# A change to a kernel

A Trainium2 kernel in raw Bass. Each change is traced through the code before it is run; then its result is given, and at the end why.

## The inputs

From the reference program:

~~~python
D_MODEL = 1024
BATCH = 1
SEQ = 512
DEPTH = 1
ATT_GROUPS = ((128, 1), (512, 4), (2048, 16))
ATT_HEADS_PER_GROUP = 4
ATT_HEADS = ATT_HEADS_PER_GROUP * len(ATT_GROUPS)
ATT_HEAD_DIM = 128
ATT_BLOCK = 128
ATT_W = ATT_HEADS * ATT_HEAD_DIM
ATT_OUT_W = ATT_HEADS_PER_GROUP * ATT_HEAD_DIM
RET_HEADS = 4
RET_QK_DIM = D_MODEL // RET_HEADS
RET_V_DIM = 2 * D_MODEL // RET_HEADS
RET_QK_W = RET_HEADS * RET_QK_DIM
RET_V_W = RET_HEADS * RET_V_DIM
RET_CHUNK = 128
D_FF = 4 * D_MODEL
IN_SPLITS = (ATT_W, ATT_W, ATT_W, RET_QK_W, RET_QK_W, RET_V_W, RET_V_W, D_MODEL, D_MODEL)
IN_W = sum(IN_SPLITS)
EPS = 1e-6
DEPTH_2 = 2
N_A_LAYERS = DEPTH_2 // 2
N_B_LAYERS = DEPTH_2 - N_A_LAYERS
EXPAND = 2
CONV_D = EXPAND * D_MODEL
CONV_WIDTH = 3
N_HEADS = 16
HEAD_DIM = D_MODEL // N_HEADS
N_KV_GROUPS = 4
HEADS_PER_GROUP = N_HEADS // N_KV_GROUPS
ATTN_D = N_HEADS * HEAD_DIM
KV_D = N_KV_GROUPS * HEAD_DIM
N_BRANCH = 3
N_KV_STREAMS = 6
ROT_DIM = HEAD_DIM // 4
N_LOCAL = 2
def setup_inputs(seed=0):
    out = dict(first_inputs(seed))
    for name, value in second_inputs(seed + 1).items():
        if name != "x":
            out[name + "_2"] = value
    return out
def setup_inputs(seed=0):
    import zlib
    import numpy as np
    out = dict(_drawn_inputs(seed))
    spreads = {}
    factors = {'norm1_g': 2.975,
     'q_norm_g': 8.0,
     'k_norm_g': 8.0,
     'ret_gn_g': 7.076,
     'ret_gn_b': 7.146,
     'norm2_g': 2.84,
     'a_norm_2': 21.392,
     'kv_norm_2': 64.0,
     'cmp_pos_k_2': 64.0,
     'cmp_w1_k_2': 27.696,
     'cmp_w2_k_2': 28.568,
     'cmp_pos_v_2': 124.109,
     'b_norm_2': 64.0,
     'final_norm_2': 162.093,
     'w_kv_2': 3.305,
     'cmp_w1_v_2': 8.0,
     'cmp_w2_v_2': 6.757,
     'b_w_in_2': 3.22,
     'b_w_out_2': 3.173}
    for name, (base, spread) in spreads.items():
        noise = np.random.default_rng([zlib.crc32(name.encode()), seed]).standard_normal(out[name].shape)
        drawn = base * np.exp(spread * noise) if base else spread * noise
        out[name] = jnp.asarray(drawn.astype(out[name].dtype))
    for name, factor in factors.items():
        out[name] = (out[name] * factor).astype(out[name].dtype)
    return out
~~~

## The kernel

This version passes the check below. Parts that the changes do not touch are left out, as marked.

~~~python
from contextlib import ExitStack
import numpy as np
import concourse.bass as bass
from concourse import mybir
F32 = mybir.dt.float32
F32R = mybir.dt.float32r
BF16 = mybir.dt.bfloat16
ALU = mybir.AluOpType
ACT = mybir.ActivationFunctionType
AX = mybir.AxisListType.X
S = 512
D = 1024
EPS = 1e-6
BIG = 1e30
NRAW = 3
NSPLIT = 2
TURN = (1, 4, 4)
ATT_SCALE = 128 ** -0.5
NSA_SCALE = 64 ** -0.5
VECS = {}
_at = 0
for _name, _n in (("norm1_g", 8), ("norm2_g", 8), ("a_norm_2", 8), ("kv_norm_2", 8), ("b_norm_2", 8),
                  ("q_norm_g", 12), ("k_norm_g", 12), ("ret_gn_g", 16), ("ret_gn_b", 16), ("a_conv_w_2", 48),
                  ("cmp_pos_k_2", 32), ("cmp_pos_v_2", 32)):
    VECS[_name] = (_at, _at + _n)
    _at += _n
NVEC = _at
def constants():
    f = np.float32
    i = np.arange(128)
    ident = np.eye(128, dtype=f)
    base = np.concatenate([ident, np.ones((128, 128), f)], 1)
    d = (i[:, None] - i[None, :]).astype(f)
    cur = np.where(d >= 0, d, f(BIG)).astype(f)
    prev = np.where(d <= 0, d + 128, f(BIG)).astype(f)
    none = np.full((128, 128), BIG, f)
    d2 = np.where((d >= 0) & (i[:, None] % 4 == i[None, :] % 4), d * 4, f(BIG)).astype(f)
# ... lines 38 to 44 stand in the diff
    pick, spread = pick.reshape(128, 48), spread.reshape(128, 512)
    dist = np.concatenate([none, cur, prev, cur, prev, cur, np.where(d >= 0, d * 4, f(BIG)).astype(f), d2, pick, spread], 1).astype(f)
    dec = []
    q = np.arange(S)
    for h in range(4):
        lg = np.log(f(1.0) - f(2.0) ** f(-5.0 - h)).astype(f)
        df = (q[None, :] - i[:, None]).astype(f)
        dec.append(np.where(df >= 0, np.exp(lg * np.maximum(df, 0)) / 16, 0).astype(f))
    dec = np.concatenate(dec, 1).astype(f)
    inv = (f(500000.0) ** (-np.arange(0, 16, 2, dtype=f) / f(16))).astype(f)
    ang = (np.arange(S, dtype=f)[None, :] * inv[:, None]).astype(f)
    cos, sin = np.ones((128, S), f), np.zeros((128, S), f)
    rot = np.zeros((128, 128), f)
    for b in (0, 64):
        cos[b:b + 8] = np.cos(ang)
        cos[b + 8:b + 16] = np.cos(ang)
        sin[b:b + 8] = -np.sin(ang)
        sin[b + 8:b + 16] = np.sin(ang)
        for x in range(8):
            rot[b + x + 8, b + x] = 1
            rot[b + x, b + x + 8] = 1
    causal = np.where(d >= 0, 0, -BIG).astype(f)
    ends = np.arange(32) * 16 + 31
    cm = []
    for qb in range(4):
        ok = (ends[None, :] <= (qb * 128 + i)[:, None]) & (np.arange(32) < 31)[None, :]
        cm.append(np.where(ok, 0, -BIG).astype(f))
        if qb == 0:
            keep = ok.astype(f)
    nsa = np.concatenate([rot, cos, sin, causal] + cm + [keep], 1).astype(f)
    return {"c_base": base, "c_dist": dist, "c_dec": dec, "c_nsa": nsa}
CHUNKS = []
TILES = {}
ORDER = []
def rows_of(w, r0, K, c0, C):
    return w[r0:r0 + K * 128, c0:c0 + C].rearrange("(k p) c -> p k c", p=128)
def chunk(name, matrix, r0, K, c0, C, kind="split"):
    CHUNKS.append((name, matrix, r0, K, c0, C, kind))
def col(key, name, c0, K, xs, freed):
    TILES[key] = ("col", (name,), c0, 128, K, xs, freed)
def rows(key, matrix, r0, c0, xs, freed, form="row", kind="split"):
    names = [(*key, half) for half in range(2)]
    for half in range(2):
        chunk(names[half], matrix, r0 + half * 512, 4, c0, 512, kind)
    for b in range(4):
        TILES[(*key, b)] = (form, tuple(names), b, 512, 8, xs, freed)
def lay_out():
    for g in range(3):
        for part, off in (("q", 0), ("k", 1536), ("v", 3072)):
            rows((part, g), "w_in", 0, off + g * 512, ("x", 0), "out_a" if part == "v" else "out_d",
                 "turned" if g else "row")
    def ret_qk(h):
# ... lines 97 to 251 left out
def make_order():
# ... lines 253 to 261 left out
    for g in range(3):
# ... lines 263 to 269 left out
        for h in range(4):
            for what in ("scores", "probs", "values"):
                extra.append((at + ATT[what, g, h], (what, g * 4 + h)))
    extra += [(at + ATT["log"], ("mix_log",)), (at + ATT["lse"], ("mix_turn",)), (at + ATT["pick"], ("mix_pick",))]
# ... lines 274 to 343 left out
    for r in range(len(UNITS) + LAG + 1):
# ... lines 345 to 354 left out
        if 0 <= r - 1 < len(UNITS):
            o.append(("rate", r - 1))
# ... lines 357 to 389 left out
ATT = {("norm", "q", 0, 0): 26, ("turn", "q", 0, 0): 39, ("norm", "q", 0, 1): 27, ("turn", "q", 0, 1): 46,
# ... lines 391 to 393 left out
       ("scores", 0, 0): 15, ("probs", 0, 0): 38, ("values", 0, 0): 45, ("scores", 0, 1): 24,
       ("probs", 0, 1): 39, ("values", 0, 1): 62, ("scores", 0, 2): 55, ("probs", 0, 2): 71,
       ("values", 0, 2): 76, ("scores", 0, 3): 75, ("probs", 0, 3): 92, ("values", 0, 3): 101,
# ... lines 397 to 400 left out
       ("scores", 1, 0): 21, ("probs", 1, 0): 31, ("values", 1, 0): 36, ("scores", 1, 1): 24,
       ("probs", 1, 1): 34, ("values", 1, 1): 53, ("scores", 1, 2): 42, ("probs", 1, 2): 65,
       ("values", 1, 2): 81, ("scores", 1, 3): 76, ("probs", 1, 3): 93, ("values", 1, 3): 95,
# ... lines 404 to 407 left out
       ("scores", 2, 0): 11, ("probs", 2, 0): 22, ("values", 2, 0): 37, ("scores", 2, 1): 13,
       ("probs", 2, 1): 36, ("values", 2, 1): 50, ("scores", 2, 2): 36, ("probs", 2, 2): 42,
       ("values", 2, 2): 62, ("scores", 2, 3): 38, ("probs", 2, 3): 53, ("values", 2, 3): 63, "log": 68,
# ... lines 411 to 465 left out
    def tell(self, name, *key, by=1):
        self.count[name] = self.count.get(name, 0) + by
        self.at[name, *key] = self.count[name]
        self.newest = name, self.count[name]
        return self.sem(name), by
    def told(self, name, *key):
        return self.sem(name), self.at[name, *key] if self.counted else 1
# ... lines 473 to 475 left out
        name, value = self.at["end", phase, engine] if self.counted else (next(iter(self.sems)), 1)
# ... lines 477 to 481 left out
    def wait_ge(self, sem, value):
        if self.passed.get(id(sem), 0) < value:
            self.passed[id(sem)] = value
            if self.e is not None:
                self.e.wait_ge(sem, value)
class Counted:
    def then_inc(self, sem, by):
        return self
class Counter:
    def nothing(self, *args, **kw):
        return Counted()
    wait_ge = matmul = transpose = activation = copy = tensor_copy = tensor_tensor = tensor_scalar = nothing
    scalar_tensor_tensor = tensor_reduce = reciprocal = memset = bn_stats = bn_aggr = dma_start = nop = nothing
class Ring:
    def __init__(self, numbers, held):
        self.numbers, self.held, self.n, self.got = numbers, held, 0, {}
    def take(self, key, leaves):
        b = self.numbers[self.n % len(self.numbers)]
        self.n += 1
        self.got[key] = b
        before = self.held.get(b)
        self.held[b] = leaves
        return b, before
def build(nc, a, out):
    with ExitStack() as ctx:
        program(nc, ctx, a, out)
def program(nc, ctx, a, out):
    S_ = Signals(nc, ctx)
    tell, told, ended = S_.tell, S_.told, S_.ended
    def sb(name, shape, dt=F32, c=ctx):
        return c.enter_context(nc.sbuf_tensor(name, shape, dt))
    banks = [ctx.enter_context(nc.psum_tensor(f"bank{i}", [128, 512], F32)) for i in range(8)]
    base = sb("base", [128, 256])
    ident, ones = base[:, 0:128], base[:, 128:256]
    vec = sb("vec", [128, NVEC])
    eps = sb("eps", [128, 1])
    rs = sb("rs", [128, S])
    xh = sb("xh", [128, 8, S], F32R)
    xl = sb("xl", [128, 8, S], F32R)
    raw = [sb(f"raw{i}", [128, 2048]) for i in range(NRAW)]
    wh = [sb(f"wh{i}", [128, 2048], F32R) for i in range(NSPLIT)]
    wl = [sb(f"wl{i}", [128, 2048], F32R) for i in range(NSPLIT)]
    tmp = [sb(f"tmp{i}", [128, S]) for i in range(4)]
    tmp45 = sb("tmp4", [128, 2, S])
    tmp += [tmp45[:, 0, :], tmp45[:, 1, :]]
    early = ExitStack()
    xT = sb("xT", [128, 8, S], F32, early)
    def v_(name, j=None):
        lo, hi = VECS[name]
        return vec[:, lo:hi] if j is None else vec[:, lo + j:lo + j + 1]
    with ExitStack() as ph:
        xn = sb("xn", [128, 4, D], F32, ph)
        xs = sb("xs", [128, 4, D], F32, ph)
        xr = sb("xr", [128, 4, 4], F32, ph)
    with ExitStack() as top:
        oa = sb("oa", [128, 4, S], F32, top)
        yb = sb("yb", [128, 8, S], F32, top)
        qk = [sb(f"qk{i}", [128, S], F32, top) for i in range(8)]
        with ExitStack() as mid:
            vN = [sb(f"vN{i}", [128, 4, S], F32, mid) for i in range(2)]
# ... lines 542 to 547 stand in the diff
                qn = sb("qn", [128, 4, S], F32, ph)
                qs = sb("qs", [128, 4, 12], F32, ph)
            with ExitStack() as ph:
                dec = sb("dec", [128, S], F32, ph)
                rsT = [sb(f"rsT{kb}", [128, S - 128 * kb], F32, ph) for kb in range(4)]
                oN = sb("roN", [128, 4, S], F32, ph)
                orh = sb("orh", [128, 4, S], F32R, ph)
                orl = sb("orl", [128, 4, S], F32R, ph)
                bn = sb("bn", [128, 4, 12], F32, ph)
        with ExitStack() as ph:
            oah = sb("oah", [128, 4, S], F32R, ph)
            oal = sb("oal", [128, 4, S], F32R, ph)
            yh = sb("yh", [128, 8, S], F32R, ph)
            yl = sb("yl", [128, 8, S], F32R, ph)
    with ExitStack() as ph:
        hh = sb("hh", [128, 16, S], F32R, ph)
        hl = sb("hl", [128, 16, S], F32R, ph)
    with ExitStack() as ph:
        cyh = sb("cyh", [128, 16, S], F32R, ph)
        cyl = sb("cyl", [128, 16, S], F32R, ph)
        vp = [sb(f"vp{i}", [128, S + 2], F32, ph) for i in range(2)]
        rs2 = sb("rs2", [128, S], F32, ph)
    ph3 = ExitStack()
    oT = sb("oT", [128, 8, S], F32, ph3)
    nqr = [sb(f"nqr{p}", [128, 4, S], F32, ph3) for p in range(2)]
    with ExitStack() as ph:
        nqu = [sb(f"nqu{p}", [128, 4, S], F32, ph) for p in range(2)]
    pcs = [sb(f"pc{p}", [128, 2, 2, S], F32R, ph3) for p in range(2)]
    with ExitStack() as ph:
        cb = sb("cb", [128, 256], BF16, ph)
        cm = sb("cm", [128, 160], F32, ph)
        kcT = sb("kcT", [128, 2, 32], F32, ph)
        vc = sb("vc", [128, 4, 128], F32R, ph)
        ksT = sb("ksT", [128, 2, 2, S], F32, ph)
        v2 = sb("v2", [128, 4, 8, 128], F32R, ph)
        zx = sb("zx", [128, 2, S], F32, ph)
        with ExitStack() as ph2:
            cn = sb("cn", [128, 1280], F32, ph2)
            w2 = sb("w2", [128, 2, 2, 64], F32, ph2)
            rsn = sb("rsn", [128, 4], F32, ph2)
            hid = [sb(f"hid{n}", [128, 2, 2, 2, 32], F32, ph2) for n in range(2)]
        with ExitStack() as ph4:
            th2 = sb("th2", [128, 2 * S], F32R, ph4)
            tl2 = sb("tl2", [128, 2 * S], F32R, ph4)
    fg = sb("fg", [128, D], F32, ph3)
    ph3.close()
    early.close()
# ... lines 595 to 601 stand in the diff
    rot, cos, sin, causal = cn[:, 0:128], cn[:, 128:640], cn[:, 640:1152], cn[:, 1152:1280]
    cmask, keep = cm[:, 0:128], cm[:, 128:160]
    gts = rs[:, 0:192].rearrange("p (b h c) -> p b h c", b=4, h=16)
    sl = [rs[:, 192 + 48 * i:240 + 48 * i] for i in range(2)]
    cw = [rs[:, 288 + 32 * i:320 + 32 * i] for i in range(2)]
    probs_n = [*tmp[0:4], raw[2][:, 0:S], raw[2][:, S:2 * S]]
    stage = [raw[2][0:64, (2 + f) * S:(3 + f) * S] for f in range(2)]
    ss = rs[:, 352:384].rearrange("p (b x) -> p b x", b=4)
    cs = [tmp[2 + i // 2][:, i % 2 * 256:i % 2 * 256 + 256] for i in range(4)]
    idb, cab = cb[:, 0:128], cb[:, 128:256]
    Ab = nqu[0][:, :, :].rearrange("p (a b) (c d) -> p a b c d", a=2, c=2)
    Fb = [t[:, :, :].rearrange("p (a b) (c d) -> p a b c d", a=2, c=2) for t in (nqu[1], nqr[1])]
    XS = {"x": (xh, xl, "xl"), "or": (orh, orl, "orl"), "oa": (oah, oal, "oal"), "y": (yh, yl, "yl"),
          "h": (hh, hl, "hl"), "cy": (cyh, cyl, "cyl"), "z": (xh, xl, "zl")}
    held = {}
    rings = {}
    def new_rings():
        held.clear()
        rings.update(main=Ring((0, 1, 2, 3, 4), held), aux=Ring((5, 6, 7), held), ssq=Ring((7,), held),
                     x_in=Ring((4, 5, 6, 7), held), cmp_k=Ring((6, 7), held), cmp_v=Ring((4, 5), held),
                     aux_k=Ring((3, 4), held), main_k=Ring((0, 1, 2), held), cmp_n=Ring((5, 6, 7), held),
                     scores_n=Ring((0, 1, 2), held), turn_n=Ring((3, 4), held), acc=Ring((5, 6), held),
                     main_n=Ring((7,), held), bo=Ring((0, 1, 2, 3), held))
    kv_late = {("gate",)} | {("nz", f) for f in range(4)} | {("nq", p, i) for p in range(2) for i in range(4)}
    late = {("nz", f) for f in range(4, 8)} | {("bo", 0, b) for b in range(4)}
    last = {("bo", 1, b) for b in range(4)}
    def ring_of(key):
        return "main_n" if key in late else "main_k" if key in kv_late else "bo" if key in last else "main"
    def bank_of(ring, key):
        return banks[rings[ring].got[key]]
    def tile_bank(key):
        return bank_of(ring_of(key), key)
    def order(ap, R):
        return ap.rearrange("p (i r) -> p r i", r=R) if R > 1 else ap.rearrange("p (r i) -> p r i", r=1)
    def blocks(ap, R):
        return ap.rearrange("p (r i) -> p r i", r=R)
    def qk_slot(part, g, h):
        return qk["qk".index(part) * 4 + h]
    def ret_slot(part, h, j):
        return qk[(h % 2) * 4 + ("rq", "rk").index(part) * 2 + j]
    def head_qk(H):
        return ("q", *divmod(H, 4)), ("k", *divmod(H, 4))
    def box(p, qb):
        return sl[(p * 4 + qb) % 2]
    def z_slot(f):
        return oT[:, 4 + f, :] if f < 4 else zx[:, f - 4, :] if f < 6 else tmp45[:, f - 6, :]
    def xo(b, c=None):
        return oT[:, slice(0, 8) if c is None else slice(4 * c, 4 * c + 4), b * 128:(b + 1) * 128]
    def pc_rows(qb, f):
        return slice(64 * (qb // 2) + 32 * f, 64 * (qb // 2) + 32 * f + 32)
    def pair_of(G, f):
# ... lines 653 to 669 left out
    def follow(*parts):
        named = {f.__name__.rstrip("_"): f for f in parts}
        for what, *k in ORDER:
            if what in named:
                named[what](*k)
    def tensor(e):
# ... lines 676 to 750 left out
                    o = bank[:, (b % (512 // Wd)) * Wd:(b % (512 // Wd) + 1) * Wd]
                    if g == 0 and b == 0:
                        e.matmul(o[:, 0:128], lq, kT[:, 0:128], start=True, stop=True)
                        m = e.matmul(o[:, 128:256], lq, kT[:, 0:128], start=True, stop=True)
                    elif g == 0:
                        m = e.matmul(o, lq, kT[:, (b - 1) * 128:(b + 1) * 128], start=True, stop=True)
                    else:
                        m = e.matmul(o, lq, kT[:, b * 128:(b + 1) * 128], start=True, stop=True)
                m.then_inc(*tell("scores", H, j))
        def probs(H):
            g = H // 4
            scv = pbuf[H % 2][:, 0:1024 if g == 0 else 512].rearrange("p (b k) -> p b k", b=4)
            for j in range(2 if g == 0 else 1):
                bank = take("aux", ("probs", H, j), ("pt", H, j))
                if g == 0:
                    cols = [(0, 1), (1, 0), (1, 1), (2, 0), (2, 1), (3, 0), (3, 1)][4 * j:4 * j + 4]
                else:
                    cols = [(b, 0) for b in range(4)]
                w.wait_ge(*told("pn", H))
                for n, (b, k) in enumerate(cols):
                    m = e.transpose(bank[:, n * 128:(n + 1) * 128], scv[:, b, k * 128:(k + 1) * 128], ident)
                m.then_inc(*tell("probs", H, j))
        def values(H):
            g, h = divmod(H, 4)
            pt, vv = ptb[H % 2], vN[g % 2]
            bank = take("aux", ("values", H), ("og", H))
            w.wait_ge(*told("pt", H, 1 if g == 0 else 0))
            w.wait_ge(*told("out_a", ("v", g, 3)))
            hd = slice(h * 128, h * 128 + 128)
            for b in range(4):
                o = bank[:, b * 128:(b + 1) * 128]
                if g == 0:
                    if b:
                        e.matmul(o, vv[:, b - 1, hd], pt[:, (2 * b - 1) * 128:2 * b * 128], start=True, stop=False)
                    m = e.matmul(o, vv[:, b, hd], pt[:, 2 * b * 128:(2 * b + 1) * 128], start=b == 0, stop=True)
                else:
                    m = e.matmul(o, vv[:, b, hd], pt[:, b * 128:(b + 1) * 128], start=True, stop=True)
            m.then_inc(*tell("values", H))
        def mix_turn():
            bank = take("aux", ("lse",), ("lseT",))
            w.wait_ge(*told("lse"))
            e.transpose(bank[0:48, 0:128], mx, ident).then_inc(*tell("lse_turned"))
        def mix_pick():
            for g in range(3):
                bank = take("aux", ("pick", g), ("mix_w", g))
                w.wait_ge(*told("lseT"))
                w.wait_ge(*told("dist"))
                for b in range(4):
                    o = order(bank[0:4, :], TURN[g])[:, b, :] if g else bank[0:4, b * 128:(b + 1) * 128]
                    m = e.matmul(o, pick[:, g, b, :], lseT[:, :], start=True, stop=True)
                m.then_inc(*tell("pick", g))
        def mix(h):
# ... lines 803 to 809 stand in the diff
            bank = take("aux", ("decay", h, kb), ("rsT", h, kb))
            for j in range(2):
                w.wait_ge(*told("out_a" if j else "out_d", ("rq", h, j)))
                w.wait_ge(*told("out_a" if j else "out_d", ("rk", h, j)))
                kT, qT = ret_slot("rk", h, j), ret_slot("rq", h, j)
                m = e.matmul(bank[:, 0:n], kT[:, kb * 128:(kb + 1) * 128], qT[:, kb * 128:], start=j == 0, stop=j == 1)
            m.then_inc(*tell("decay", h, kb))
        def ret(h, qb):
            rv = vN[(h + 1) % 2]
            bank = take("aux", ("ret", h, qb), ("oN", h, qb))
            w.wait_ge(*told("out_a", ("rv", h, 3)))
            for kb in range(qb + 1):
                w.wait_ge(*told("rsT", h, kb))
                m = e.matmul(bank[:, :], rsT[kb][:, (qb - kb) * 128:(qb - kb + 1) * 128], rv[:, kb, :],
                             start=kb == 0, stop=kb == qb)
            m.then_inc(*tell("ret", h, qb))
        def gated_ret(h, jj):
            bank = take("aux", ("gated_ret", h, jj), ("ret_gain", h, jj))
            for qb in range(4):
                w.wait_ge(*told("oN", h, qb))
                m = e.transpose(bank[:, qb * 128:(qb + 1) * 128], oN[:, qb, jj * 128:(jj + 1) * 128], ident)
            m.then_inc(*tell("oN_turned", h, jj))
        def turn_rs():
            bank = take("aux", ("turn_rs",), ("rsn",))
            w.wait_ge(*told("rs", 3))
            for b in range(4):
                m = e.transpose(bank[:, b * 128:(b + 1) * 128], rs[:, b * 128:(b + 1) * 128], ident)
            m.then_inc(*tell("rs_turned"))
        def rope_k(n, p):
            bank = take("aux", ("rope_k", n, p), ("rope_sin", "k", n, p))
            w.wait_ge(*told("cn"))
            w.wait_ge(*told("out_d", (("ks", "kw")[n], p)))
            e.matmul(bank[:, :], rot, tmp[2 + p][:, :], start=True, stop=True).then_inc(*tell("rope", "k", n, p))
        def rope_q(p, i):
            bank = take("aux_k", ("rope_q", p, i), ("rope_sin", "q", p, i))
            w.wait_ge(*told("cn"))
            w.wait_ge(*told("out_a", ("nq", p, i)))
            e.matmul(bank[:, :], rot, nqu[p][:, i, :], start=True, stop=True).then_inc(*tell("rope", "q", p, i))
        def compress(n):
            accs = [take("cmp_v" if n else "cmp_k", ("cmp", n, mt), ("hid", n, mt)) for mt in range(2)]
            w.wait_ge(*told(f"fold{n}"))
            for c in range(2):
                i = PLACE["w1", "kv"[n], c]
                wt = raw[SLOT[i]][:, :].rearrange("p (l c) -> p l c", l=8)
                w.wait_ge(*told(f"raw{SLOT[i]}", i))
                for l8 in range(8):
                    src = Fb[n][:, :, :, c, :].rearrange("p f g (r n) -> p (f g) r n", r=8)[:, :, l8, c:c + 31]
                    for mt in range(2):
                        m = e.matmul(accs[mt][:, 0:124].rearrange("p (g n) -> p g n", g=4),
                                     wt[:, l8, mt * 128:(mt + 1) * 128], src,
                                     start=c == 0 and l8 == 0, stop=c == 1 and l8 == 7)
                m.then_inc(*tell("w1", "kv"[n], c))
# ... lines 862 to 963 left out
        follow(x_in, x_raw, sum_squares, mm, turn_qk, scores, probs, values, mix_turn, mix_pick, mix, decay, ret, gated_ret,
               turn_rs, rope_k, rope_q, compress, compressed_k, compressed_v, gates, cmp_scores, cmp_turn,
               cmp_values, scores_n, turn_n, values_n, x_out, end)
    def scalar(e):
# ... lines 968 to 1004 left out
        def x_in(k):
# ... lines 1006 to 1009 left out
            if k == 7:
                e.dma_start(dist[:, :], a["c_dist"]).then_inc(*tell("dist", by=16))
# ... lines 1012 to 1086 left out
        def probs(H):
            for j in range(2 if H < 4 else 1):
                n = 512 if H >= 4 or j == 0 else 384
                w.wait_ge(*told("probs", H, j))
                if H >= 2:
                    w.wait_ge(*told("values", H - 2))
                e.copy(ptb[H % 2][:, j * 512:j * 512 + n], bank_of("aux", ("probs", H, j))[:, 0:n]).then_inc(
# ... lines 1094 to 1098 left out
        def mix_log():
            w.wait_ge(*told("exp", 11))
            w.wait_ge(*told("pn", 11))
            w.wait_ge(*told("rc", "att", 11))
            act(rden, den, ACT.Ln).then_inc(*tell("ln"))
# ... lines 1104 to 1329 left out
        follow(w_, w_part, w_piece, x_norm, x_in, x_raw, square, root, norm, v, rv, q, k_, norm_qk, turn_qk, scores, probs, values, mix_log, mix_turn, mix_pick, rq, rk,
# ... lines 1331 to 1333 left out
    def vector(e):
# ... lines 1335 to 1341 left out
        def w_part(k):
            w.wait_ge(*told("hi_part", k))
            c = slice(k * 512, (k + 1) * 512)
            e.tensor_tensor(wl[0][:, c], raw[0][:, c], wh[0][:, c], ALU.subtract).then_inc(
# ... lines 1346 to 1351 left out
        def x_in(k):
            w.wait_ge(*told("xh", 0, k))
            stt(xl[:, k, :], bank_of("x_in", ("x_in", k))[:, :], v_("norm1_g", k), xh[:, k, :], ALU.mult,
                ALU.subtract).then_inc(*tell("xl", 0, k))
# ... lines 1356 to 1363 left out
        def w_(j):
            name = SPLIT[j]
            w.wait_ge(*told("hi", name))
            for r, hi, lo in split_views(name, raw[SLOT[PLACE[name]]], wh[WSLOT[name]], wl[WSLOT[name]]):
                m = e.tensor_tensor(lo, r, hi, ALU.subtract)
            m.then_inc(*tell("lo", name))
        def w_piece(name, x):
            s, c = WSLOT[name], slice(x * 512, x * 512 + 512)
            w.wait_ge(*told("hi", name, x))
            e.tensor_tensor(wl[s][:, c], raw[SLOT[PLACE[name]]][:, c], wh[s][:, c], ALU.subtract).then_inc(
# ... lines 1374 to 1384 left out
        def norm(s, k):
# ... lines 1386 to 1395 left out
            if k:
                w.wait_ge(*told("xh", s, k - 1))
                e.tensor_tensor(xl[:, k - 1, :], tmp[2 + (k - 1) % 3][:, :], xh[:, k - 1, :], ALU.subtract).then_inc(
# ... lines 1399 to 1402 left out
            e.tensor_reduce(qs[:, b, 0:4], tmp[n % 2][:, :].rearrange("p (h d) -> p h d", h=4), AX, ALU.add).then_inc(
                *tell("ssq_qk", *key))
        def q(*key):
            sum_qk("q", *key)
        def k_(*key):
            sum_qk("k", *key)
        def norm_qk(*key):
            part, g, b = key
            n = QK.index((part, g))
            w.wait_ge(*told("sd", "qk", *key))
            e.reciprocal(qs[:, b, 8:12], qs[:, b, 4:8]).then_inc(*tell("rc", "qk", *key))
            if n:
                w.wait_ge(*told("qk_turned", *QK[n - 1], 3))
            w.wait_ge(*told("rc", "qk", *key))
            e.tensor_tensor(qn[:, b, :].rearrange("p (h d) -> p h d", h=4),
                            tile_bank(key)[:, :].rearrange("p (h d) -> p h d", h=4),
                            qs[:, b, 8:12].unsqueeze(2).broadcast_to([128, 4, 128]), ALU.mult).then_inc(
                *tell("out_d", key))
        def turn_qk(part, g, h):
            if h % 2 == 0:
                return
            w.wait_ge(*told("qk_turned", part, g, h))
            if g:
                w.wait_ge(*told("scores", g * 4 + h - 4, 1 if g == 1 else 0))
            e.tensor_scalar(qk_slot(part, g, h)[:, :], bank_of("aux", ("turn_qk", part, g, h))[:, :],
                            v_(f"{part}_norm_g", g * 4 + h), None, ALU.mult).then_inc(*tell("qT_d", part, g, h))
        def scores(H):
            g = H // 4
            slope = 2.0 ** (-8.0 * (H + 1) / 12)
            sc = pbuf[H % 2]
            nb, Wd = (2, 256) if g == 0 else (1, 128)
            scv = sc[:, 0:4 * Wd].rearrange("p (b k) -> p b k", b=4)
            c = slice(H * 4, H * 4 + 4)
            w.wait_ge(*told("dist"))
            if H >= 2:
                w.wait_ge(*told("probs", H - 2, 1 if H - 2 < 4 else 0))
            for j in range(nb):
                bank = bank_of("aux", ("scores", H, j))
                if g == 0:
                    i0, o, i1 = dist[:, j * 256:j * 256 + 512], sc[:, j * 512:j * 512 + 512], bank[:, :]
                else:
                    i0 = dist[:, 768 + (g - 1) * 128:896 + (g - 1) * 128].unsqueeze(1).broadcast_to([128, 4, 128])
                    o = sc[:, 0:512].rearrange("p (b k) -> p b k", b=4)
                    i1 = bank[:, :].rearrange("p (b k) -> p b k", b=4)
                w.wait_ge(*told("scores", H, j))
                stt(o, i0, -slope / ATT_SCALE, i1, ALU.mult, ALU.add).then_inc(*tell("bias", H, j))
            w.wait_ge(*told("bias", H, nb - 1))
            e.tensor_reduce(mx[:, c], scv, AX, ALU.max).then_inc(*tell("mx", H))
            w.wait_ge(*told("mx", H))
            e.tensor_scalar(nmx[:, c], mx[:, c], -ATT_SCALE, None, ALU.mult).then_inc(*tell("nmx", H))
            w.wait_ge(*told("exp", H))
            e.reciprocal(rden[:, c], den[:, c]).then_inc(*tell("rc", "att", H))
        def mix_log():
            w.wait_ge(*told("ln"))
            e.tensor_tensor(mx, rden, nmx, ALU.subtract).then_inc(*tell("lse"))
        def mix_pick():
            M = tmp[2]
            L = [bank_of("aux", ("pick", g)) for g in range(3)]
            w.wait_ge(*told("pick", 0))
            e.tensor_copy(M[0:4, :], L[0][0:4, :]).then_inc(*tell("mix_m", 0))
            for g in (1, 2):
                w.wait_ge(*told("pick", g))
                w.wait_ge(*told("mix_m", g - 1))
                e.tensor_tensor(M[0:4, :], M[0:4, :], L[g][0:4, :], ALU.max).then_inc(*tell("mix_m", g))
            w.wait_ge(*told("mix_m", 2))
            es = [tmp[3 + g] for g in range(3)]
            for g in range(3):
                e.tensor_tensor(es[g][0:4, :], L[g][0:4, :], M[0:4, :], ALU.subtract).then_inc(*tell("mix_w", g))
            w.wait_ge(*told("mix_e", 2))
            w.wait_ge(*told("mix_w", 2))
            e.tensor_tensor(M[0:4, :], es[0][0:4, :], es[1][0:4, :], ALU.add).then_inc(*tell("mix_z", 0))
            w.wait_ge(*told("mix_z", 0))
            e.tensor_tensor(M[0:4, :], M[0:4, :], es[2][0:4, :], ALU.add).then_inc(*tell("mix_z", 1))
            w.wait_ge(*told("mix_z", 1))
# ... lines 1477 to 1483 stand in the diff
                w.wait_ge(*told("spread", h, g))
                w.wait_ge(*told("og", g * 4 + h))
                e.tensor_tensor(o, o, bank_of("aux", ("spread", h, g))[:, :], ALU.mult).then_inc(*tell("mixed", h, g))
            w.wait_ge(*told("mixed", h, 2))
            e.tensor_tensor(og[h], og[h], og[4 + h], ALU.add).then_inc(*tell("mixed_two", h))
            w.wait_ge(*told("mixed_two", h))
            e.tensor_tensor(og[h], og[h], og[8 + h], ALU.add).then_inc(*tell("oa", h))
        def ret_qk(part, h, j):
            if j:
                return
            key = (part, h, j)
            w.wait_ge(*told("tile", key))
            w.wait_ge(*(told("scores", 11, 0), told("scores", 11, 0), told("decay", 0, 3), told("decay", 1, 3))[h])
            e.tensor_copy(ret_slot(*key)[:, :], tile_bank(key)[:, :]).then_inc(*tell("out_d", key))
        def rq(h, j):
            ret_qk("rq", h, j)
        def rk(h, j):
            ret_qk("rk", h, j)
        def decay(h, kb):
            n = S - 128 * kb
            w.wait_ge(*told("decay", h, kb))
            w.wait_ge(*told("dec", h))
            if h:
                w.wait_ge(*told("ret", h - 1, 3))
            else:
                after("att")
            e.tensor_tensor(rsT[kb][:, :], bank_of("aux", ("decay", h, kb))[:, 0:n], dec[:, 0:n], ALU.mult).then_inc(
                *tell("rsT", h, kb))
        def ret(h, qb):
            b, bank = bn[:, qb, :], bank_of("aux", ("ret", h, qb))
            w.wait_ge(*told("ret", h, qb))
            e.bn_stats(b[:, 0:6], bank[:, :]).then_inc(*tell("bn_stats", h, qb))
            w.wait_ge(*told("bn_stats", h, qb))
            e.bn_aggr(b[:, 6:8], b[:, 0:6]).then_inc(*tell("bn", h, qb))
            w.wait_ge(*told("sd", "bn", h, qb))
            e.reciprocal(b[:, 9:10], b[:, 8:9]).then_inc(*tell("rc", "bn", h, qb))
            if h:
                w.wait_ge(*told("oN_turned", h - 1, 3))
            w.wait_ge(*told("rc", "bn", h, qb))
            e.tensor_scalar(oN[:, qb, :], bank[:, :], b[:, 6:7], b[:, 9:10], ALU.subtract, ALU.mult).then_inc(
                *tell("oN", h, qb))
        def gated_ret(h, jj):
            f, t2 = h * 4 + jj, tmp[4 + jj % 2]
            w.wait_ge(*told("oN_turned", h, jj))
            if jj >= 2:
                w.wait_ge(*told("orl", h, jj - 2))
            elif h:
                w.wait_ge(*told("orl", h - 1, jj + 2))
            e.tensor_scalar(t2[:, :], bank_of("aux", ("gated_ret", h, jj))[:, :], v_("ret_gn_g", f), v_("ret_gn_b", f),
                            ALU.mult, ALU.add).then_inc(*tell("ret_gain", h, jj))
            w.wait_ge(*told("ret_gain", h, jj))
# ... lines 1535 to 1537 left out
            e.tensor_tensor(orl[:, jj, :], t2[:, :], orh[:, jj, :], ALU.subtract).then_inc(*tell("orl", h, jj))
# ... lines 1539 to 1544 left out
        def split_oa(h):
            w.wait_ge(*told("oah", h))
            e.tensor_tensor(oal[:, h, :], oa[:, h, :], oah[:, h, :], ALU.subtract).then_inc(*tell("oal", h))
# ... lines 1548 to 1552 left out
        def pa(c, j):
# ... lines 1554 to 1562 left out
            e.tensor_tensor(yl[:, f, :], sg[:, :], yh[:, f, :], ALU.subtract).then_inc(*tell("yl", f))
        def add_x(key, k, s, gname):
# ... lines 1565 to 1584 left out
            e.tensor_tensor(xl[:, k, :], t[:, :], xh[:, k, :], ALU.subtract).then_inc(*tell("xl", s, k))
# ... lines 1586 to 1591 left out
        def up(f, c, j):
# ... lines 1593 to 1604 left out
            e.tensor_tensor(hl[:, n, :], t[:, :], hh[:, n, :], ALU.subtract).then_inc(*tell("hl", f, n))
# ... lines 1606 to 1634 left out
        def z(c, j):
# ... lines 1636 to 1644 left out
            e.tensor_tensor(cyl[:, f, :], t[:, :], cyh[:, f, :], ALU.subtract).then_inc(*tell("cyl", f))
# ... lines 1646 to 1648 left out
        def vsw(b):
            key = ("vsw", b)
            w.wait_ge(*told("v_hi", b))
            stt(v2[:, b, :, 0:64], tile_bank(key)[:, :].rearrange("p (n d) -> p n d", n=8), rsn[:, b:b + 1],
                v2[:, b, :, 64:128], ALU.mult, ALU.subtract).then_inc(*tell("out_d", key))
# ... lines 1654 to 1714 left out
        def compressed_v():
            bank = bank_of("aux_k", ("cmp_v",))
            w.wait_ge(*told("vc_hi"))
            for x in range(4):
                r = slice(32 * x, 32 * x + 32)
                m = e.tensor_tensor(vc[r, x % 2::2, 0:64],
                                    bank[r, 0:256].rearrange("p (g d) -> p g d", g=4)[:, x % 2::2, :],
                                    vc[r, x % 2::2, 64:128], ALU.subtract)
# ... lines 1723 to 1741 left out
        def cmp_scores(p, qb):
# ... lines 1743 to 1758 left out
            e.tensor_tensor(sv, sv, wt[:, 0:8].unsqueeze(2).broadcast_to([128, 8, 32]), ALU.subtract).then_inc(
# ... lines 1760 to 1777 left out
        def cmp_turn(p, qb):
            for f in range(2):
                r = pc_rows(qb, f)
                w.wait_ge(*told("pc_hi", p, qb, f))
                e.tensor_tensor(pcs[p][r, qb % 2, 1, :], bank_of("cmp_n", ("cmp_turn", p, qb, f))[0:32, :],
                                pcs[p][r, qb % 2, 0, :], ALU.subtract).then_inc(*tell("pc_lo", p, qb, f))
# ... lines 1784 to 1796 left out
        def rate(u):
# ... lines 1798 to 1802 left out
        def turn_n(u):
# ... lines 1804 to 1806 left out
            for f in range(2):
                hi, lo = pair_of(G, f)
                w.wait_ge(*told("hi_n", u, f))
                e.tensor_tensor(lo[:, o:o + m], bank_of("turn_n", ("turn_n", u, f))[:, 0:m], hi[:, o:o + m],
                                ALU.subtract).then_inc(*tell("lo_n", u, f))
# ... lines 1812 to 1819 left out
                        bank_of("acc", (p, qb, f))[0:64, :].rearrange("p (j a q) -> p a j q", j=2, a=2)[:, x],
                        stage[f].rearrange("p (j a q) -> p a j q", j=2, a=2)[:, x], ALU.add)
                m.then_inc(*tell("gathered", p, qb, f))
        def gate_o(p, qb):
            c = slice(qb * 128, qb * 128 + 128)
            w.wait_ge(*told("silu", 4 * p + 3))
            w.wait_ge(*told("gathered", p, qb, 1))
            for k, z in ((4, zx), (6, tmp45)) if p else ((0, oT),):
                n = 2 if p else 4
                m = e.tensor_tensor(oT[:, k:k + n, c], oT[:, k:k + n, c], z[:, 0 if p else 4:2 if p else 8, c], ALU.mult)
            m.then_inc(*tell("silu_mul", p, qb))
        def split_o(p, qb):
            c = slice(qb * 128, qb * 128 + 128)
            w.wait_ge(*told("zh", p, qb))
            e.tensor_tensor(xl[:, 4 * p:4 * p + 4, c], oT[:, 4 * p:4 * p + 4, c], xh[:, 4 * p:4 * p + 4, c],
                            ALU.subtract).then_inc(*tell("zl", p, qb))
        def bo(c, b):
            key = ("bo", c, b)
            o = xo(b, c)
            w.wait_ge(*told("tile", key))
            w.wait_ge(*told(f"x{b}", "back"))
            e.tensor_tensor(o, o, tile_bank(key)[:, :].rearrange("p (j q) -> p j q", j=4), ALU.add).then_inc(
                *tell("out_d", key))
            if c:
                w.wait_ge(*told("ss", key))
                e.tensor_reduce(ss[:, b, 4:5], ss[:, b, 0:2], AX, ALU.add).then_inc(*tell("ssum", b))
                w.wait_ge(*told("sd", "fin", b))
                e.reciprocal(ss[:, b, 6:7], ss[:, b, 5:6]).then_inc(*tell("rc", "fin", b))
                w.wait_ge(*told("rc", "fin", b))
                w.wait_ge(*told("fg"))
                stt(xo(b), xo(b), ss[:, b, 6:7], fg[:, :].rearrange("p (j q) -> p j q", j=8), ALU.mult,
                    ALU.mult).then_inc(*tell("fin", b))
        def end(phase):
            S_.close(phase, "dve")
        follow(x_in, w_part, w_piece, x_norm, square, w_, root, norm, q, k_, norm_qk, turn_qk, scores, mix_log, mix_pick, mix, rq, rk, decay, ret, gated_ret, pb, split_oa,
               gb, pa, wo, down, ao, up, c_, u, b_, z, nsa_consts, ck, cv, turn_rs, ks, kw, rope_k, hidden, compressed_k,
               compressed_v, gates, nq_, rope_q, vsw, cmp_scores, cmp_turn, scores_n, rate, turn_n, gather, gate_o,
               split_o, bo,
               end)
    def pool(e):
        w = Queue(e)
        def rate(u):
            p, qb, n, i0, cnt = UNITS[u]
            N, wt = (qb + 1) * 128, box(p, qb)
            w.wait_ge(*told("rc", "nsa", u))
            w.wait_ge(*told("gts"))
            for f in range(2):
                c, t = f * 8 + n * 4 + i0, probs_n[(2 * u + f) % 6]
                w.wait_ge(*told("exp_n", u, f))
                for j in range(cnt):
                    x = t[:, j * N:(j + 1) * N]
# ... lines 1871 to 1877 stand in the diff
        for b in range(4):
            e.dma_start(xn[:, b, :], a["x"][0, b * 128:(b + 1) * 128, :]).then_inc(*tell(f"x{b}", by=16))
        e.dma_start(vec[:, :], a["vecs"]).then_inc(*tell("vec", by=16))
        for n, (name, matrix, r0, K, c0, C, kind) in enumerate(CHUNKS):
            slot = SLOT[n]
            if slot in SLOT[:n]:
                old = CHUNKS[max(x for x in range(n) if SLOT[x] == slot)]
                w.wait_ge(*(told("w1", *old[0][1:]) if old[6] == "whole" else told("lo", old[0], 3) if old[0] in PIECED else told("lo", old[0])))
            m = a[matrix]
            if kind == "pair":
                for f in range(2):
                    e.dma_start(raw[slot][:, :].rearrange("p (k f c) -> p k f c", k=4, f=2)[:, :, f, :],
                                rows_of(m, r0, 4, c0 + f * 512, 256)).then_inc(*tell(f"raw{slot}", n, by=16))
            elif kind == "heads":
                for f in range(2):
                    e.dma_start(raw[slot][:, :].rearrange("p (k f c) -> p k f c", k=8, f=2)[:, :, f, :],
                                rows_of(m, 0, 8, r0 * 512 + f * 256 + c0 * 128, 128)).then_inc(
                        *tell(f"raw{slot}", n, by=16))
            else:
                e.dma_start(raw[slot][:, 0:K * C].rearrange("p (k c) -> p k c", k=K), rows_of(m, r0, K, c0, C)).then_inc(
                    *tell(f"raw{slot}", n, by=16))
        for b in range(4):
            w.wait_ge(*told("zl", 1, b))
            for x in range(2):
                w.wait_ge(*told(f"x_mid{x}", 3, x))
            e.dma_start(xo(b), x_mid[b].rearrange("p (j q) -> p j q", j=8)).then_inc(*tell(f"x{b}", "back", by=16))
        for b in range(4):
            w.wait_ge(*told("fin", b))
            e.dma_start(out[0, b * 128:(b + 1) * 128, :].rearrange("p (j q) -> p j q", j=8), xo(b)).then_inc(
                *tell("out", b, by=16))
        w.wait_ge(*told("out", 3))
    def all_engines(pe, act, dve, gp, sp):
        new_rings()
        S_.count.clear()
        tensor(pe)
        scalar(act)
        vector(dve)
        pool(gp)
        sync(sp)
    all_engines(*[Counter() for _ in range(5)])
    S_.counted = True
    S_.count.clear()
    new_rings()
    block = ctx.enter_context(nc.Block())
    @block.tensor
    def _(e):
        tensor(e)
    @block.scalar
    def _(e):
        scalar(e)
    @block.vector
# ... lines 1929 to 1966 left out
~~~

## The check

Each version is built for the chip and then run in the instruction-level simulator with its race detector on. The run must end, and the outputs must be finite and agree with the reference within bounds. A version can fail by a data race, a semaphore race, a deadlock, NaN or inf, wrong values, a read of memory that it has not written, or a refusal by the build. The simulator fills memory that was never written with NaN and refuses most reads of bytes that still belong to an earlier tile. The race detector takes semaphore waits and drains, with what follows from them, as order. Queue order serves between TensorE's matmuls and transposes, except in the row-tile case below; on another engine it does not order a compute instruction's write after an earlier compute instruction's read, whatever the distance. It also counts as data races, when nothing orders them, two engines on one PSUM bank and 32-partition quadrant, reads included; two matmuls from different row tiles of one tiling mode into one bank and quadrant; and two Pool instructions in which different Q7 cores both read or both write the same 16 partitions, the cores being counted from each operand's start partition. A wait on an engine's compute instruction covers its earlier compute instructions. Most reads of SBUF or PSUM bytes last written under another tensor's name are refused, padding included.

## Change 1, to the kernel above

~~~diff
--- before.py
+++ after.py
@@ -38,7 +38,7 @@
     pick = np.zeros((128, 3, 4, 4), f)
     spread = np.zeros((128, 4, 128), f)
     for h in range(4):
-        spread[h, h] = 1
+        spread[h, h] = spread[32 + h, h] = 1
         for g in range(3):
             for b in range(4):
                 pick[(g * 4 + h) * 4 + b, g, b, h] = 1
@@ -542,6 +542,8 @@
             with ExitStack() as ph:
                 dist = sb("dist", [128, 1584], F32, ph)
                 lseT = sb("lseT", [48, 128], F32, ph)
+                with ExitStack() as ph2:
+                    alphas = sb("alphas", [64, 4 * S], F32R, ph2)
                 pbuf = [sb(f"pb{i}", [128, 2 * S], F32, ph) for i in range(2)]
                 ptb = [sb(f"pt{i}", [128, 7 * 128], F32, ph) for i in range(2)]
                 st = sb("st", [128, 4, 48], F32, ph)
@@ -595,7 +597,8 @@
     pair = [(sb(f"th{i}", [128, 2 * S], F32R), sb(f"tl{i}", [128, 2 * S], F32R)) for i in range(2)] + [(th2, tl2)]
     x_mid = nc.dram_tensor("x_mid", (4, 128, D), F32, kind="Internal").ap()
     pick = dist[0:48, 1024:1072].rearrange("p (g b h) -> p g b h", g=3, b=4)
-    spread = dist[0:4, 1072:1584].rearrange("p (h d) -> p h d", h=4)
+    alpha = alphas[:, 0:1536].rearrange("p (g t) -> p g t", g=3)
+    spread = alphas[:, 1536:2048].rearrange("p (h d) -> p h d", h=4)
     og = [oa[:, i, :] for i in range(4)] + [yb[:, i, :] for i in range(8)]
     den, nmx, mx, rden = (st[:, i, :] for i in range(4))
     dec_v = a["c_dec"].rearrange("p (h t) -> p h t", h=4)
@@ -803,7 +806,7 @@
             for g in range(3):
                 bank = take("aux", ("spread", h, g), ("mixed", h, g))
                 w.wait_ge(*told("alpha", g))
-                e.matmul(bank[:, :], spread[:, h, :], tmp[3 + g][0:4, :], start=True, stop=True).then_inc(
+                e.matmul(bank[:, :], spread[:, h, :], alpha[:, g, :], start=True, stop=True).then_inc(
                     *tell("spread", h, g))
         def decay(h, kb):
             n = S - 128 * kb
@@ -1477,7 +1480,13 @@
             e.reciprocal(M[0:4, :], M[0:4, :]).then_inc(*tell("mix_z", 2))
             w.wait_ge(*told("mix_z", 2))
             for g in range(3):
-                e.tensor_tensor(es[g][0:4, :], es[g][0:4, :], M[0:4, :], ALU.mult).then_inc(*tell("alpha", g))
+                e.tensor_tensor(es[g][0:4, :], es[g][0:4, :], M[0:4, :], ALU.mult).then_inc(*tell("mix_a", g))
+            w.wait_ge(*told("alpha_zero"))
+            for g in range(3):
+                w.wait_ge(*told("mix_a", g))
+                e.tensor_copy(alpha[0:4, g, :], es[g][0:4, :]).then_inc(*tell("mix_hi", g))
+                w.wait_ge(*told("mix_hi", g))
+                e.tensor_tensor(alpha[32:36, g, :], es[g][0:4, :], alpha[0:4, g, :], ALU.subtract).then_inc(*tell("alpha", g))
         def mix(h):
             for g in range(3):
                 o = og[g * 4 + h]
@@ -1871,7 +1880,13 @@
                     m = e.tensor_scalar(x, x, wt[:, 32 + c + j:33 + c + j],
                                         gts[:, qb, (p * 2 + f) * 4 + i0 + j, 1 + n:2 + n], ALU.mult, ALU.mult)
                 m.then_inc(*tell("rated", u, f))
-        follow(rate)
+        def mix_log():
+            w.wait_ge(*told("probs", 11, 0))
+            w.wait_ge(*told("probs", 10, 0))
+            w.wait_ge(*told("dist"))
+            e.memset(alphas[:, 0:1536], 0.0)
+            e.tensor_copy(alphas[:, 1536:2048], dist[0:64, 1072:1584]).then_inc(*tell("alpha_zero"))
+        follow(mix_log, rate)
     def sync(e):
         w = Queue(e)
         e.dma_start(base[:, :], a["c_base"]).then_inc(*tell("base", by=16))
~~~

### Trace

1. Hunks in order.
   - Constants: `spread` gets a second set of ones, in rows 32 to 35 of the `c_dist` input.
   - Allocation: `alphas`, [64, 2048] F32R, is opened in a nested `ph2` that closes before `pbuf`.
   - Views: `alpha` is columns 0:1536 and `spread` is columns 1536:2048 of `alphas`; `spread` no longer views `dist`.
   - PE `mix`: the moving operand becomes `alpha[:, g, :]`, so K goes from 4 to 64 and the dtype from F32 to F32R.
   - DVE `mix_pick`: the product now signals `mix_a`, then a copy (`mix_hi`) and a subtract (`alpha`) follow.
   - Pool: a new `mix_log` clears `alphas`, copies `spread` in, and signals `alpha_zero`.

2. Constant layout. The columns before `spread` are 128 (`none`) + 5×128 + 128 + 128 = 1024, then 48 for `pick`, so `spread` sits at 1072:1584. The Pool source `dist[0:64, 1072:1584]` is exactly that block and includes rows 32 to 35. For h = 0 the ones stand in rows 0 and 32; for h = 3 in rows 3 and 35. All other rows are zero. The array has 128 rows, so index 35 is in range.

3. Space. `alphas` takes 2048 × 4 = 8192 bytes per partition. `pb0` and `pb1` take 4096 each and are opened right after `ph2` closes. Stack-like reuse lays `alphas` columns 0:1024 over `pb0` and 1024:2048 over `pb1`. The peak does not grow. The overlay raises the question that matters: are all users of `pbuf` finished before the Pool writes?

4. Last users of `pbuf`. Head 10 uses `pbuf[0]`, head 11 `pbuf[1]`. The PE reads them in `probs`, signalling `tell("probs", H, j)`; the Pool waits for `probs` of 11 and of 10. If 11's count is the higher, the second wait is absorbed by `passed`, which is correct because one count covers the other. The DVE writes `bias` and reads in the `mx` reduce; that leads through `mx` and `nmx` to the exponent, whose body is left out, and PE `probs` waits on `told("pn", H)`. ACT `mix_log` also treats `exp` and `pn` of 11 as the end of the softmax, and DVE `mix_log` waits on its `ln`.

5. The upper halves, columns 512:1024 of each buffer, were last used by heads 2 and 3 (g = 0). DVE `scores(4)` waits on `told("probs", 2, 1)` and `scores(5)` on `probs` 3, 1. Both are earlier on the PE queue than `probs` 11, and a wait on a PE instruction covers earlier ones. Nothing of `pbuf` is read after head 11, since `values` reads `ptb`, which is allocated past these bytes.

6. Pool body. The memset writes partitions 0 to 63, columns 0:1536; the copy writes the same partitions, columns 1536:2048, from `dist` starting at partition 0. Could the cores clash? The Trainium skill's GPSIMD reference warns that consecutive Pool instructions are no barrier between cores, but here every operand starts at partition 0, so core k touches only its own sixteen partitions, and the columns are disjoint. Only the copy increments `alpha_zero`; the check's rule that a wait covers earlier instructions of the engine takes in the memset. Both operands are SBUF, so the no-PSUM rule is not touched. `told("dist")` covers the DMA.

7. Legality of F32R on Pool memset and copy: zero and one are exact. The Trainium skill does not say that Pool may not write this dtype. `Counter` has both `memset` and `tensor_copy`, so the dry pass runs. This remains a small doubt.

8. DVE trips.
   - g = 0: wait `alpha_zero`, wait `mix_a` 1, copy `es[0][0:4]` into `alpha[0:4, 0, :]` (`mix_hi` 1), wait it, subtract into `alpha[32:36, 0, :]` (`alpha` 1).
   - g = 1 and g = 2 repeat with counts 2 and 3.

   Each read after write has its own wait. The overwrite of the Pool's zeros is ordered by `alpha_zero`.

9. Is the subtract legal? Inputs `es[g][0:4]` and `alpha[0:4, g, :]` both start at partition 0, so the VectorE page's hang rule for two SBUF inputs in different quadrants does not apply. The output starts at partition 32. An output quadrant that differs from that of the last output into the same memory only makes an instruction held under that page's model. `cmp_turn` likewise writes rows at `pc_rows` from `bank[0:32]`. The start address is a 4-byte multiple.

10. Matmul. `spread[:, h, :]` is [64, 128] and `alpha[:, g, :]` is [64, 512], both F32R from partition 0; the output is a full bank of 512 fp32. Row h contributes hi and row 32 + h contributes lo, each times one, so the sum is nearly the fp32 weight. Rows 4 to 31 and 36 to 63 are zero on both sides, and those bytes were written under the name `alphas`, so neither NaN nor a foreign-name read appears. The high part is rounded by the F32R output, and the low part is taken against the rounded value, the same form as `w_`.

11. Visibility to the PE. For its operands `mix` waits only on `told("alpha", g)`. That DVE instruction follows its wait on `alpha_zero`, so the Pool's writes of zeros and of `spread` are ordered before the matmul by what follows from the waits. Dropping the direct PE read of `dist` takes no wait with it.

12. `tmp[3]` to `tmp[5]`. Earlier the PE read them; now the DVE reads them last. A later DVE write, `gated_ret` into `tmp[4 + jj % 2]`, is not ordered by the queue alone. For h = 0 it waits on `oN_turned`, which the PE raised after waiting on `oN`, a later DVE instruction than `alpha`, given the mix precedes the returns. Writers that waited on `spread` are covered because `spread` follows `alpha`. ACT writers of these buffers are left out.

13. Deadlock. Pool waits on PE `probs` 11, which needs DVE `scores(11)`, ACT and `pn`. DVE waits on the Pool's `alpha_zero` only in `mix_pick`, itself after `lse`, which needs `exp` and `pn` of 11; the transposes of head 11 depend on nothing in `mix_pick`. The Pool's `rate` is much later. No cycle. `follow` keys on `mix_log`, an entry of `ORDER`.

14. Phase end. The next phase reuses `dist` and `alphas`. The Pool has no `end`, but its read of `dist` is before `alpha_zero`, hence before the DVE's close, and the PE's reads come before `spread`, which DVE `mix` waits on. Three semaphore names are added (`mix_a`, `mix_hi`, `alpha_zero`), each raised by one engine; the total cannot be formed from the printed lines.

15. Weighing. No fault was found. The riskiest access is the Pool's write of `alphas` over `pbuf`; `w.wait_ge(*told("probs", 11, 0))` closes it. Residual doubts are the builder's view of F32R on Pool and the unseen semaphore total. The forecast is that the version will pass.

Verdict before the run: it passes the check (chance of passing: 82 in 100).

### Result

The version was refused by the build.

~~~text
AssertionError: memset: ap has dtype dt.float32r, which MEMSET cannot write (the compiler back end fails NEFF generation with NCC_IXCG864, an ISA check); memset a float32 bitcast of the access pattern instead, ap.bitcast(dt.float32), which fills it with the constant's float32 bits (a float32r matmul truncates the low 12 mantissa bits of whatever the tile holds)
  line 1948, in _: pool(e)
  line 1889, in pool: follow(mix_log, rate)
  line 677, in follow: named[what](*k)
  line 1887, in mix_log: e.memset(alphas[:, 0:1536], 0.0)
~~~

## Trying a fix

The build stops in the Pool's `mix_log`, at line 1887, `e.memset(alphas[:, 0:1536], 0.0)`. The change allocates `alphas` as `[64, 4 * S]` in F32R, so this slice carries `dt.float32r`, a dtype that MEMSET cannot write; NCC_IXCG864 is the code the message names. The line is the change's own. Step 7 of the trace weighed only whether zero is exact, and the dry pass proves nothing about dtypes, because `Counter` accepts any operand. A repair can clear the same 1536 columns on 64 partitions under a dtype MEMSET takes, while `alphas` stays F32R for the matmul. A float32 bitcast on this one access does that, and the bits of 0.0 are the same. Allocating `alphas` as F32 instead would touch every reader and the rounding of the high part. No other printed changed line is a memset.

~~~diff
--- before.py
+++ after.py
@@ -1885,5 +1885,5 @@
             w.wait_ge(*told("probs", 10, 0))
             w.wait_ge(*told("dist"))
-            e.memset(alphas[:, 0:1536], 0.0)
+            e.memset(alphas[:, 0:1536].bitcast(F32), 0.0)
             e.tensor_copy(alphas[:, 1536:2048], dist[0:64, 1072:1584]).then_inc(*tell("alpha_zero"))
         follow(mix_log, rate)
~~~

The bitcast gives MEMSET a float32 operand over the same bytes of the same tensor, and 0.0 loses nothing when the low 12 mantissa bits are truncated. No wait, count or space total changes. What the refusal may have hidden is the Pool `tensor_copy` into F32R, the matmul with K = 64, and left-out ACT writers of `tmp[3]` to `tmp[5]`. The order over `pbuf` looks closed, so a pass is the likelier outcome. Chance of passing: 82 in 100.

The patched version passed the check.

The run confirms that the Pool memset through the float32 bitcast is accepted, and that the rest of the change, the Pool copy into F32R and the K = 64 matmul included, passes the check; the patched version was not run on a chip. The patch cures the fault for the check and gives up nothing. The cause's "weighed only whether zero is exact" is false: step 7 also cited "`Counter` has both `memset` and `tensor_copy`".

## Why change 1 failed

The deciding rule comes from the build's instruction check: a memset needs an access pattern of a dtype that it can write, whatever constant it fills in. Before the change no printed line set an F32R tile with a memset; the printed F32R writes were results of arithmetic, such as `e.tensor_tensor(lo, r, hi, ALU.subtract)`.

On a chip. The build refuses this version, so no program exists and nothing reaches a chip.

The trace in hindsight. Step 7 went wrong. It asked the right question of the right line, then answered with the value written, "zero and one are exact", and with `Counter` having the two methods. Neither bears on which output dtypes the instruction may have. The step also leaned on the absence of a rule, which does not show that a form is legal. Step 15 carried the question on only as a residual doubt, called the Pool's write over `pbuf` the riskiest access, and forecast a pass, which was wrong.

The printed code gave grounds for more weight: the new memset of an F32R tile had no precedent among the kernel's printed lines. The same step's doubt about the copy was unfounded for the check: the patched version keeps the Pool's `tensor_copy` into F32R and passes.

Step 9 likened the new subtract to `cmp_turn`; the patched version keeps that subtract unchanged, so it was not the fault. The trace named no second fault, and the run showed none.

To carry over. When a change adds a memset of a float32r tile, check the dtype of the access pattern it is given: MEMSET cannot write float32r, even for zero, and a stub dry pass proves nothing about it.
